# A change to a kernel

A Trainium2 kernel in raw Bass. Each change is traced through the code before it is run; then its result is given, and at the end why.

## The inputs

From the reference program:

~~~python
D_MODEL = 1024
BATCH = 1
SEQ = 256
DEPTH = 2
N_EVEN = (DEPTH + 1) // 2
N_ODD = DEPTH // 2
EPS = 1e-6
GLA_HEADS = 4
GLA_DK = 64
GLA_DV = 128
GLA_RANK = 16
GLA_TAU = 16.0
GLA_CHUNK = 64
GLA_QK = GLA_HEADS * GLA_DK
GLA_V = GLA_HEADS * GLA_DV
SWA_HEADS = 8
SWA_KV_HEADS = 2
SWA_HEAD_DIM = 64
SWA_GROUP = SWA_HEADS // SWA_KV_HEADS
WINDOW = 128
SWA_BLOCK = 128
SWA_Q = SWA_HEADS * SWA_HEAD_DIM
SWA_KV = SWA_KV_HEADS * SWA_HEAD_DIM
N_BUCKETS = 32
MAX_DISTANCE = 128
IN_SPLITS = (GLA_QK, GLA_QK, GLA_V, GLA_V, GLA_RANK, SWA_Q, SWA_KV, SWA_KV)
IN_COLS = GLA_QK + GLA_QK + GLA_V + GLA_V + GLA_RANK + SWA_Q + SWA_KV + SWA_KV
MIX_OUT = GLA_V + SWA_Q
POOL_WINDOWS = (2, 4, 8, 16)
POOL_GROUP = D_MODEL // 4
D_FF = 4 * D_MODEL
DEPTH_2 = 1
PLE_DIM = 256
MOBA_HEADS = 8
MOBA_HEAD_DIM = D_MODEL // 16
MOBA_WIDTH = MOBA_HEADS * MOBA_HEAD_DIM
MOBA_BLOCK = 256
MOBA_TOPK = 3
MOBA_Q_CHUNK = 64
RET_HEADS = 4
RET_HEAD_DIM = D_MODEL // 8
RET_CHUNK = 256
def setup_inputs(seed=0):
    out = dict(first_inputs(seed))
    for name, value in second_inputs(seed + 1).items():
        if name != "x":
            out[name + "_2"] = value
    return out
def setup_inputs(seed=0):
    import zlib
    import numpy as np
    out = dict(_drawn_inputs(seed))
    spreads = {}
    factors = {'gla_b_gate': 6.075,
     'gla_norm_w': 5.666,
     'attn_sinks': 8.0,
     'attn_norm_2': 3.161,
     'ret_norm_2': 7.448,
     'ffn_norm_2': 11.904,
     'conv_b_2': 31.371,
     'ple_norm_2': 200.0,
     'final_norm_2': 23.822,
     'p_2': 8.0,
     'w_ple_2': 8.0,
     'w_ple_gate_2': 8.0}
    for name, (base, spread) in spreads.items():
        noise = np.random.default_rng([zlib.crc32(name.encode()), seed]).standard_normal(out[name].shape)
        drawn = base * np.exp(spread * noise) if base else spread * noise
        out[name] = __import__('jax').numpy.asarray(drawn.astype(out[name].dtype))
    for name, factor in factors.items():
        out[name] = (out[name] * factor).astype(out[name].dtype)
    return out
~~~

## The kernel

This version passes the check below. Parts that the changes do not touch are left out, as marked.

~~~python
from contextlib import ExitStack
import concourse.bass as bass
from concourse import mybir
P = 128
F32 = mybir.dt.float32
F32R = mybir.dt.float32r
I32 = mybir.dt.int32
ALU = mybir.AluOpType
ACT = mybir.ActivationFunctionType
AX_X = mybir.AxisListType.X
S = 256
D = 1024
DT = D // P
COLS = 256
KT = 8
RAW = 4
FF = 4096
FF2 = 2816
F2T = FF2 // P
# ... lines 20 to 31 stand in the diff
HEADS = 8
NEG = -1e30
HANKEL = 384
POOL_PAD = 16
N_ATTN, N_OUT = 0, 9
# ... lines 37 to 43 left out
C_ID, C_ANTI, C_HOT, C_MASK, C_DIST, C_DECAY, C_CNT = 0, 128, 256, 384, 512, 768, 1792
C_ALL = C_CNT + 4 * POOL_PAD
V_NORM, V_ADAB, V_FINAL, V_ATTN2, V_FFN2, V_PLE2, V_FINAL2 = 0, 32, 128, 136, 144, 152, 160
V_RET, V_PSCALE, V_CONVB, V_GLAW, V_BGATE, V_CONVW, V_C = 168, 172, 180, 202, 203, 205, 271
# ... lines 48 to 53 left out
class Chain:
    def __init__(self, eng, sem):
        self.eng, self.sem, self.count, self.looped = eng, sem, 0, 0
    def __call__(self, ins):
        self.count += 1
        ins.then_inc(self.sem, 1)
        self.eng.wait_ge(self.sem, self.looped + self.count)
def build(nc, x, c, norm_w, ada_w, ada_b, attn_w_in, gla_w_gate, gla_b_gate, gla_norm_w, attn_sinks,
# ... lines 62 to 64 left out
    scratch = nc.dram_tensor("bias_rows", [HEADS, HANKEL], F32)
    def k_major(w):
        return w.rearrange("(t p) n -> p t n", p=P)
    w_in = k_major(attn_w_in[0])
# ... lines 69 to 78 left out
    ada = [k_major(ada_w[m // 2, m % 2]) for m in range(4)]
    ATTN_COLS = (2064, 1552, 0, 256, 1808, 512, 768, 1024, 1280)
    GLR_COL = 1536
    ctx = ExitStack()
    with ctx:
        def sb(name, shape, dt=F32, scope=ctx):
            return scope.enter_context(nc.sbuf_tensor(name, shape, dt))
        def sem(name):
            return ctx.enter_context(nc.semaphore(name))
# ... lines 88 to 92 left out
            ada_acc = sb("ada_acc", [P, 3, D], F32, loads)
# ... lines 94 to 96 left out
        X = sb("X", [P, DT, S])
        h_hi = sb("h_hi", [P, DT, S], F32R)
        h_lo = sb("h_lo", [P, DT, S], F32R)
        HN = [sb(f"HN{s}", [P, 2, S]) for s in range(2)]
# ... lines 101 to 103 left out
        rstd = sb("rstd", [P, S])
# ... lines 105 to 108 left out
        C = sb("C", [P, C_DECAY + 4 * POOL_PAD])
        V = sb("V", [P, V_ALL])
        c_silu = sb("c_silu", [P, DT])
        c_tmp = sb("c_tmp", [P, DT])
        MOD = sb("MOD", [P, 4, 3 * DT])
        GAIN = sb("GAIN", [P, 4, DT])
# ... lines 115 to 119 left out
        with ExitStack() as att:
            MIX = sb("MIX", [P, DT, S], F32, att)
            BIAS = sb("BIAS", [P, HEADS, S], F32, att)
            Q4 = sb("Q4", [P, 4, S], F32, att)
            K4 = sb("K4", [P, 4, S], F32, att)
            V4 = sb("V4", [P, 2, 512], F32, att)
            SS = sb("SS", [P, 2, 2, S], F32, att)
            PR = sb("PR", [P, 2, 2, S], F32, att)
            PT = sb("PT", [P, 2, 4, P], F32, att)
            stat = sb("stat", [P, 2, 8], F32, att)
            sinks = sb("sinks", [P, HEADS], F32, att)
            wide = sb("wide", [P, 8, 512], F32, att)
            GV = sb("GV", [P, 2, 512], F32, att)
            GG = sb("GG", [P, 4, S], F32, att)
            GE = sb("GE", [P, 4, S], F32, att)
            reset = sb("reset", [P, 2 * S], F32, att)
            ST = sb("ST", [P, HEADS_GLA, 3, P], F32, att)
            g_hi = sb("g_hi", [P, DT, 16], F32R, att)
            g_lo = sb("g_lo", [P, DT, 16], F32R, att)
            g_raw = sb("g_raw", [P, DT, 16], F32, att)
            w_gla = sb("w_gla", [16, S], F32, att)
            GL = sb("GL", [16, S], F32, att)
            rb = sb("rb", [32, HEADS], F32, att)
# ... lines 143 to 149 left out
        with ExitStack() as gated:
# ... lines 151 to 155 left out
            x_tok = sb("x_tok", [P, 2, D], F32, gated)
            orow = sb("orow", [P, 2, D], F32, gated)
            FIN2 = sb("FIN2", [P, D], F32, gated)
        relu = HN
        p_rows, p_hi, p_lo, ple = HN[0], e_hi[:, 0:2, :], e_lo[:, 0:2, :], e_rest
        SG = HN
# ... lines 162 to 168 stand in the diff
            wide[:, n, :].rearrange("p (t s) -> p t s", t=2) for n in range(8))
        RQ, RK, RG, RT = (
# ... lines 171 to 176 stand in the diff
        ident, anti = C[:, C_ID:C_ID + P], C[:, C_ANTI:C_ANTI + P]
        chunk_mask = C[:, C_MASK:C_MASK + P].bitcast(I32)
        C_CNT_AT = C_DECAY
        KET = wide[:, 3, :].rearrange("p (a s) -> p a s", a=4)
        AM = wide[:, 6:8, :].rearrange("p k (h s) -> p k h s", h=4)
# ... lines 182 to 192 left out
        def sems(*names):
            return [sem(n) for n in names]
        c_in, consts_in, vecs_in, x_in, small_in, glr_in, table_out, table_in, decay_in, p_in, out_done = sems(
            "c_in", "consts_in", "vecs_in", "x_in", "small_in", "glr_in", "table_out", "table_in", "decay_in",
# ... lines 197 to 203 stand in the diff
        a_free = sems(*(f"a_free{n}" for n in range(4)))
        down_half, down_free0, down_free1 = sems("down_half", "down_free0", "down_free1")
        dve_step, act_step, pe_step = sems("dve_step", "act_step", "pe_step")
        norm_ready, hhi_ready, h_ready, ssq_ready, rstd_ready, ms5_scaled = sems(
            "norm_ready", "hhi_ready", "h_ready", "ssq_ready", "rstd_ready", "ms5_scaled")
        e5_hi, e5_ready = sems("e5_hi", "e5_ready")
        pool_done = sem("pool_done")
        acc_clear, mod_ready, setup_ready, c_sigmoid = sems("acc_clear", "mod_ready", "setup_ready", "c_sigmoid")
        g_split, g_ready, max_ready, prob_ready, prob_scaled, mix_ready = sems(
            "g_split", "g_ready", "max_ready", "prob_ready", "prob_scaled", "mix_ready")
        z_ready, decay_ready, exp_ready, gla_ready, osq_ready, ors_ready = sems(
            "z_ready", "decay_ready", "exp_ready", "gla_ready", "osq_ready", "ors_ready")
        vt_ready, am_clear, st_first, gate_sigmoid = sems("vt_ready", "am_clear", "st_first", "gate_sigmoid")
        uhi_ready, u_ready, pool_normed, pool_shifted, pool_squared = sems(
            "uhi_ready", "u_ready", "pool_normed", "pool_shifted", "pool_squared")
        conv_ready, gelu_ready, fhi_ready, f_ready = sems("conv_ready", "gelu_ready", "fhi_ready", "f_ready")
        e6_hi, e6_ready, x_ready = sems("e6_hi", "e6_ready", "x_ready")
        phi_ready, ple_done, token_ms, token_rstd, rows_dve, rows_act = sems(
            "phi_ready", "ple_done", "token_ms", "token_rstd", "rows_dve", "rows_act")
        fin2_in, gate_half, row_ready, row_squared = sems("fin2_in", "gate_half", "row_ready", "row_squared")
# ... lines 224 to 231 left out
                take(f"turned{r}{v - 1}", 2)
            if v >= 2:
                take(f"att_out{r}{v - 2}", 3)
# ... lines 235 to 248 stand in the diff
        take_each(("sums1", 3), ("ms1", 2), ("gate1", 3),
                  ("scale2", 3), ("ms2", 2), ("shift2", 3), ("gate2", 0), ("sums3", 3), ("ms3", 2), ("gate3", 3),
                  ("ms4", 2), ("ms5", 3))
# ... lines 252 to 254 left out
        take_each(*((f"rs{h}", h % 2) for h in range(4)))
        take_each(("ro0", 2), ("ro1", 3), ("rm0", 0), ("rm1", 1), ("rv0", 2), ("rv1", 3), ("ms6", 2),
                  ("rows0", 2), ("rows1", 3), ("rows2", 2), ("ms7", 3), ("rows3", 2))
        def bank_empty(pe, name):
            bank, before = USE[name]
            if before:
                pe.wait_ge(a_free[bank], before)
            return A[bank]
        def bank_done(name, ins):
            ins.then_inc(a_full[USE[name][0]], 1)
        def bank_full(eng, name):
            bank, before = USE[name]
            eng.wait_ge(a_full[bank], before + 1)
            return A[bank]
        def bank_read(name, ins):
            ins.then_inc(a_free[USE[name][0]], 1)
# ... lines 271 to 277 stand in the diff
            return FDOWN_KT[(n - N_FDOWN) % 3] if N_FDOWN <= n < N_PLEG else KT
        block = ctx.enter_context(nc.Block())
        @block.sync
        def _(sp):
            def load(n, src, i=0):
                if n >= RAW:
                    sp.wait_ge(lo_done, n - RAW + 1 + i * 4)
                sp.dma_start(raw[n % RAW][:, 0:k_tiles(n), :], src).then_inc(raw_full[n % RAW], 16)
# ... lines 286 to 291 stand in the diff
                        (ada_b.rearrange("l s (t p) -> (l s t) p", p=P), 96, 0, 32)]
                at = 0
                for vec in (final_norm_w, attn_norm_2, ffn_norm_2, ple_norm_2, final_norm_2, ret_norm_2,
                            pool_scale, conv_b_2, gla_norm_w, gla_b_gate):
                    flat = vec if len(vec.shape) == 1 else vec.rearrange("a d -> (a d)")
                    r = flat.rearrange("(t p) -> t p", p=P)
                    rows.append((r, r.shape[0], 1, at))
                    at += r.shape[0]
# ... lines 300 to 320 stand in the diff
                for layer in range(2):
                    with sp.Fori(0, 4) as i:
                        for j in range(4):
                            load(N_UP[layer] + j, w_up1[layer][:, :, bass.ds(i * 4 * COLS + j * COLS, COLS)], i)
                    with sp.Fori(0, 4) as i:
                        for j in range(4):
                            load(N_DOWN[layer] + j,
                                 w_down1[layer][:, j * KT:(j + 1) * KT, bass.ds(i * COLS, COLS)], i)
                    if layer == 0:
                        load(N_POOL, w_pool)
                for j in range(14):
                    load(N_IN2 + j, w_in2[:, :, j * COLS:(j + 1) * COLS])
                    if j == 4:
                        sp.wait_ge(h_ready, 4 * SPLIT["n5"] + 1)
                        sp.dma_start(DECAY, shape_consts[:, C_DECAY:C_CNT].rearrange(
                            "p (h s) -> p h s", h=4)).then_inc(decay_in, 16)
                    if j == 5:
                        sp.wait_ge(h_ready, 4 * SPLIT["n5"] + 4)
                        sp.dma_start(p_rows[:, :, :], p_2[0, 0].rearrange("(k p) d -> p k d", p=P)
                                     ).then_inc(p_in, 16)
                sp.wait_ge(lo_done, N_PLE - RAW + 1)
                sp.dma_start(raw[N_PLE % RAW][:, :, :].rearrange("p (k g) n -> p k (g n)", k=2), w_ple
                             ).then_inc(raw_full[N_PLE % RAW], 16)
# ... lines 344 to 352 left out
                sp.wait_ge(e6_ready, 4)
# ... lines 354 to 359 left out
                for j in range(4):
                    load(N_PLEG + j, w_pleg[:, :, j * COLS:(j + 1) * COLS])
                for k, done in ((1, rows_dve), (0, rows_act)):
                    sp.wait_ge(done, 1)
                    sp.dma_start(out[0, k * P:(k + 1) * P, :], orow[:, k, :]).then_inc(out_done, 16)
                sp.wait_ge(out_done, 32)
        @block.gpsimd
        def _(pool):
# ... lines 368 to 386 stand in the diff
                pool.dma_start(ada_raw[ADA_SLOT[f]][:, :],
                               ada[m][:, bass.ds(i, 1), part * D:(part + 1) * D].rearrange(
                                   "p a n -> p (a n)")).then_inc(ada_full[ADA_SLOT[f]], 16)
            THIRDS = (((1, GATE), (2, SCALE), (2, SHIFT)), ((2, GATE), (3, SCALE), (3, SHIFT)))
            for q, (m, part) in enumerate(THIRDS[0]):
                pool.wait_ge(ada_used, ada_before(ADA_C + q))
                load(ADA_C + q, m, 0, part)
            bank_was_read(pool, "sums1")
            pool.memset(ada_acc[:, :, :], 0.0)
            pool.memset(late_acc[:, :, :], 0.0).then_inc(acc_clear, 1)
            with pool.Fori(1, DT) as i:
                for q, (m, part) in enumerate(THIRDS[0]):
                    pool.wait_ge(ada_used, i * 3 + (ADA_C + q - 2))
                    load_at(ADA_C + q, m, part, i)
            with pool.Fori(0, DT) as i:
                for q, (m, part) in enumerate(THIRDS[1]):
                    pool.wait_ge(ada_used, i * 3 + (ADA_D + q - 2))
                    load_at(ADA_D + q, m, part, i)
            bank_was_read(pool, "gate2")
            pool.memset(late_acc[:, GATE, :], 0.0).then_inc(acc_clear, 1)
            with pool.Fori(0, DT) as i:
                pool.wait_ge(ada_used, i + ADA_E)
                load_at(ADA_E, 3, GATE, i)
        @block.tensor
        def _(pe):
# ... lines 412 to 450 left out
            def early_block(n, u, ready, steps, norms=()):
# ... lines 452 to 454 left out
                for ks in (range(6), range(6, 8)):
                    for m in range(2):
                        cols = slice(m * P, m * P + P)
                        for k in ks:
# ... lines 459 to 462 left out
                            pe.matmul(o, wh, e_hi[:, k, :], start=m == 0 and k == 0, stop=False,
                                      skip_group_check=True)
                            pe.matmul(o, wh, e_lo[:, k, :], start=False, stop=False, skip_group_check=True)
                            last = pe.matmul(o, wl, e_hi[:, k, :], start=False, stop=k == 7,
                                             skip_group_check=True)
# ... lines 468 to 485 left out
            def mean_square(norm, squares=sq_sum):
                pe.wait_ge(ssq_ready, SQUARES[norm])
# ... lines 488 to 491 left out
            def add_sums(name, thirds, blocks):
                dst = bank_empty(pe, name)
                pe.wait_ge(ada_used, blocks)
                for n, (m, part) in enumerate(thirds):
                    for t in range(DT):
                        last = pe.matmul(dst[:, DT * n + t:DT * n + t + 1],
                                         sums_of(m, part)[:, part, t * P:(t + 1) * P],
                                         ones[:, 0:1], start=True, stop=True)
                bank_done(name, last)
# ... lines 501 to 539 left out
            bank_done("c", pe.transpose(bank_empty(pe, "c")[:, 0:DT], vrows[0:DT, 3, :], C[0:DT, C_ID:C_ID + DT]))
            def turn_x(q):
                dst = bank_empty(pe, f"x{q}")
                for t in range(2):
                    for k in range(2):
# ... lines 545 to 564 stand in the diff
                for m in range(2):
# ... lines 566 to 578 stand in the diff
            for t in range(DT):
                last = product(dst[0:16, 0:S], g_hi[:, t, :], g_lo[:, t, :], h_hi[:, t, :], h_lo[:, t, :],
                               t == 0, t == DT - 1)
            bank_done("glr", last)
            pe.wait_ge(vt_ready, 1)
            dst = bank_empty(pe, "vt")
            for k in range(2):
                last = pe.transpose(dst[:, k * P:k * P + P], VT[:, k * P:k * P + P], ident)
# ... lines 587 to 592 stand in the diff
                                 start=True, stop=True)
            bank_done("logits", last)
            pe.wait_ge(g_free[0], 1)
            pe.wait_ge(g_free[1], 1)
            scores(0, 0)
# ... lines 598 to 604 stand in the diff
            turned(0, 1)
            weighted(0, 0)
            second_half(3)
# ... lines 608 to 679 left out
            for m in range(2):
                bank_was_read(pe, f"go{m}")
                dst = bank_empty(pe, f"gm{m}")
                bank_done(f"gm{m}", pe.matmul(halves(dst), ones[:, :], OSQ[:, 2 * m:2 * m + 2, :],
                                              start=True, stop=True))
            second_half(8)
# ... lines 686 to 691 stand in the diff
            def up(layer):
                with pe.Fori(0, 4) as i:
                    for j in range(4):
# ... lines 695 to 735 left out
            add_sums("sums3", ((3, SHIFT), (3, SCALE)), ADA_E)
            dst = bank_empty(pe, "ms3")
            for g in range(4):
                pe.wait_ge(pool_squared, g + 1)
                for m in range(2):
                    last = pe.matmul(dst[:, 0:S], ones[:, :], pool_squares[g][:, m, :],
# ... lines 742 to 748 stand in the diff
                block_ready(N_IN2 + j)
                g_empty(U_IN2 + j)
                for m in range(2):
# ... lines 752 to 896 left out
        def _(dve):
            chain = Chain(dve, dve_step)
            ada_at = [0]
            def split_lo(n, i=0):
                k = k_tiles(n)
                dve.wait_ge(hi_done, n + 1 + i * 4)
                dve.tensor_tensor(w_lo[n % 2][:, 0:k, :], raw[n % RAW][:, 0:k, :],
                                  w_hi[n % 2][:, 0:k, :].bitcast(F32), ALU.subtract).then_inc(lo_done, 1)
            def ada_sum(f, m, k, part, i=0):
                if f in ADA_EARLY:
                    n = ADA_EARLY.index(f)
                    src = early[n]
                    dve.wait_ge(early_full[n], 16)
                else:
                    src = ada_raw[ADA_SLOT[f]][:, :]
                    dve.wait_ge(ada_full[ADA_SLOT[f]], 16 * ADA_LOADS[f] + i * 32)
                acc = sums_of(m, part)[:, part, :]
                if m < 2 and k == 0 and part != GATE or f == 2 * DT:
                    dve.tensor_scalar(acc, src, c_silu[:, 0:1], None, ALU.mult).then_inc(ada_used, 1)
                    return
                since = 3 if ADA_C <= f < ADA_E else 2 if ADA_B <= f < ADA_C else 1
                step = 2 if f >= ADA_E else 6
                dve.wait_ge(ada_used, f - since + 1 + i * step)
                dve.scalar_tensor_tensor(out=acc, in0=src, scalar=c_silu[:, bass.ds(i * 2 + k, 1)], in1=acc,
                                         op0=ALU.mult, op1=ALU.add).then_inc(ada_used, 1)
            def ada_next(count):
                for f in range(ada_at[0], ada_at[0] + count):
                    if f < ADA_B:
                        part, k = first_block(f)
                        ada_sum(f, 0, k, part)
                    else:
                        ada_sum(f, 1, (f - ADA_B) // 2, (SCALE, SHIFT)[f % 2])
                ada_at[0] += count
            THIRDS = (((1, GATE), (2, SCALE), (2, SHIFT)), ((2, GATE), (3, SCALE), (3, SHIFT)))
            def ada_pair(layer, n, i):
                m, part = THIRDS[layer][n % 3]
                ada_sum((ADA_C, ADA_D)[layer] + n, m, n // 3, part, i)
            def thirds(name, m, first, count):
                at = 3 * DT * m + DT * first
                src = bank_full(dve, name)
                bank_read(name, dve.tensor_tensor(
                    MOD[:, :, :].rearrange("p m n -> p (m n)")[:, at:at + DT * count], src[:, 0:DT * count],
                    V[:, V_ADAB + at:V_ADAB + at + DT * count], ALU.add))
                bank_was_read(dve, name)
            def factor(m):
                return dve.scalar_tensor_tensor(out=GAIN[:, m, :], in0=MOD[:, m, DT:2 * DT], scalar=1.0,
                                                in1=V[:, DT * m:DT * (m + 1)], op0=ALU.add, op1=ALU.mult)
            def modulation(m):
                thirds(f"sums{m}", m, SHIFT, 2)
                factor(m).then_inc(mod_ready, 1)
                dve.wait_ge(mod_ready, {1: 1, 3: 2}[m])
            ssq = [0]
            def add_squares(t, first):
# ... lines 950 to 956 left out
                dve.wait_ge(ssq_ready, ssq[0])
# ... lines 958 to 977 left out
            def residual_tile(phase, n, g, m, gate, i=0):
# ... lines 979 to 985 left out
                if gate is None:
                    part = HN[0][:, m, :]
                    dve.tensor_tensor(part, A[m][:, 0:S], rstd[:, :], ALU.mult).then_inc(free, 1)
# ... lines 989 to 1004 left out
            def low_pair(split, p, src, position=None, shift=None):
                position = p if position is None else position
                dve.wait_ge(hhi_ready, 4 * SPLIT[split] + position + 1)
                hi = h_hi[:, 2 * p:2 * p + 2, :].bitcast(F32)
                if shift is None:
                    ins = dve.tensor_tensor(h_lo[:, 2 * p:2 * p + 2, :], src, hi, ALU.subtract)
                else:
                    for m in range(2):
                        ins = dve.scalar_tensor_tensor(out=h_lo[:, 2 * p + m, :], in0=src[:, m, :],
                                                       scalar=shift[:, 2 * p + m:2 * p + m + 1],
                                                       in1=hi[:, m, :], op0=ALU.add, op1=ALU.subtract)
                ins.then_inc(h_ready, 1)
            def norm(split, k, gain, shift=None, roots=rstd, before_last=None):
                dve.wait_ge(rstd_ready, k + 1)
                for p in range(5):
                    if p < 4:
                        if p >= 2:
                            dve.wait_ge(h_ready, 4 * SPLIT[split] + p - 1)
                        if p == 3 and before_last:
                            before_last()
                        for m in range(2):
                            t = 2 * p + m
                            ins = dve.scalar_tensor_tensor(out=HN[p % 2][:, m, :], in0=X[:, t, :],
                                                           scalar=gain[:, t:t + 1], in1=roots[:, :],
                                                           op0=ALU.mult, op1=ALU.mult)
                        ins.then_inc(norm_ready, 1)
                    if p >= 1:
                        dve.wait_ge(norm_ready, 4 * NORMED[split] + p)
                        low_pair(split, p - 1, HN[(p - 1) % 2][:, :, :], shift=shift)
# ... lines 1034 to 1079 left out
            dve.memset(t8[:, :], NEG).then_inc(setup_ready, 1)
            dve.wait_ge(setup_ready, 1)
            chain(dve.memset(reset[:, :].rearrange("p (c j) -> p c j", j=64)[:, :, 0:1], 0.0))
            dve.wait_ge(c_sigmoid, 1)
            src = bank_full(dve, "c")
# ... lines 1085 to 1119 stand in the diff
                                           op1=ALU.subtract))
            chain(dve.tensor_scalar(GZ, GZ, 1.0 / 16.0, None, ALU.mult))
# ... lines 1122 to 1132 stand in the diff
            dve.wait_ge(g_free[3], 1)
            dve.tensor_tensor(GQ, GQ, EB, ALU.mult)
            dve.tensor_tensor(KE, GK, KE, ALU.mult)
            dve.tensor_tensor(GK, GK, ENB, ALU.mult).then_inc(gla_ready, 1)
            scaled(0, 3)
            ada_next(2)
            split_lo(6)
# ... lines 1140 to 1193 left out
            def gated_out(m):
                mix = MIX[:, 2 * m:2 * m + 2, :]
                dve.tensor_tensor(mix, mix, GG[:, 2 * m:2 * m + 2, :], ALU.mult).then_inc(mix_ready, 1)
                dve.wait_ge(mix_ready, m + 1)
            gate_of(0)
# ... lines 1199 to 1204 stand in the diff
                low_pair("mix0", m, MIX[:, 2 * m:2 * m + 2, :], position=2 + m)
            split_lo(10)
            for j in range(4):
                residual_pair(N_OUT + j, 9 + j, 2 * j, MOD[:, 0, 2 * DT:], squares=j < 3)
                if j < 3:
                    split_lo(N_OUT + j + 2)
                    ada_next(1)
# ... lines 1212 to 1269 left out
            dve.wait_ge(rstd_ready, 3)
# ... lines 1271 to 1281 left out
            for g in range(5):
                if g < 4:
# ... lines 1284 to 1300 left out
                    dve.tensor_tensor(hn[:, :, 0:POOL_PAD], head, H[:, tiles, POOL_PAD:2 * POOL_PAD],
                                      ALU.subtract).then_inc(norm_ready, 1)
                if g >= 1:
                    dve.wait_ge(norm_ready, 4 * NORMED["pool"] + g)
# ... lines 1305 to 1314 left out
            dve.wait_ge(rstd_ready, 5)
            bank_read("ms5", dve.tensor_tensor(ln_ms5[:, :], src[:, 0:S], rstd[:, :], ALU.mult))
            bank_was_read(dve, "ms5")
            dve.tensor_tensor(ln_ms5[:, :], ln_ms5[:, :], rstd[:, :], ALU.mult).then_inc(ms5_scaled, 1)
            dve.wait_ge(rstd_ready, 6)
# ... lines 1320 to 1437 left out
            for g in range(4):
# ... lines 1439 to 1446 left out
                dve.wait_ge(hhi_ready, 4 * SPLIT["n7"] + g + 1)
# ... lines 1448 to 1453 left out
            for j in range(4):
                cols = slice(j * COLS, (j + 1) * COLS)
                for k in range(2):
                    gate = SG[j % 2][:, k, :]
# ... lines 1458 to 1473 left out
        def _(act):
            chain = Chain(act, act_step)
            def split_hi(n, i=0):
                k = k_tiles(n)
                act.wait_ge(raw_full[n % RAW], 16 * (n // RAW + 1) + i * 16)
                if n >= 2:
                    act.wait_ge(block_used, n - 1 + i * 4)
                act.activation(w_hi[n % 2][:, 0:k, :], raw[n % RAW][:, 0:k, :], ACT.Copy
                               ).then_inc(hi_done, 1)
            def root(norm):
                src = bank_full(act, f"ms{norm}")
                bank_read(f"ms{norm}", act.activation(ln_ms[:, :], src[:, 0:S], ACT.Ln, bias=eps6[:, 0:1],
                                                      scale=1.0 / D))
                bank_was_read(act, f"ms{norm}")
                act.activation(rstd[:, :], ln_ms[:, :], ACT.Exp, scale=-0.5).then_inc(rstd_ready, 1)
            def high_norm(split, shift=None, before_last=None):
                for p in range(4):
                    if p == 3 and before_last is not None:
                        split_hi(before_last)
                    act.wait_ge(norm_ready, 4 * NORMED[split] + p + 1)
                    src = HN[p % 2]
                    if shift is None:
                        ins = act.activation(h_hi[:, 2 * p:2 * p + 2, :], src[:, :, :], ACT.Copy)
                    else:
                        for m in range(2):
                            t = 2 * p + m
                            ins = act.activation(h_hi[:, t, :], src[:, m, :], ACT.Identity,
                                                 bias=shift[:, t:t + 1])
                    ins.then_inc(hhi_ready, 1)
            def high_mix(p):
                act.activation(h_hi[:, 2 * p:2 * p + 2, :], MIX[:, 2 * p:2 * p + 2, :], ACT.Copy
                               ).then_inc(hhi_ready, 1)
            def leave(n, u, dst, scale=1.0):
                act.wait_ge(block_used, n + 1)
                act.activation(dst, halves(G[u % 4]), ACT.Copy, scale=scale).then_inc(g_free[u % 4], 1)
# ... lines 1509 to 1518 left out
            def probs(r, v):
                hp, keys = v // 2, S if v % 2 else P
                act.wait_ge(max_ready, ATT_UNITS * r + v + 1)
                for e in range(2):
# ... lines 1523 to 1526 left out
                    ins = act.activation(PR[:, v % 2, e, 0:keys], SS[:, v % 2, e, 0:keys], ACT.Exp,
                                         bias=nm, accum_out=stat[:, v % 2, 4 + e:5 + e])
# ... lines 1529 to 1538 left out
            def head_roots(names, eps, roots):
                for m, name in enumerate(names):
                    src = bank_full(act, name)
                    bank_read(name, act.activation(roots[m], halves(src), ACT.Ln, bias=eps[:, 0:1],
                                                   scale=1.0 / P))
                for m, name in enumerate(names):
                    bank_was_read(act, name)
                    act.activation(roots[m], roots[m], ACT.Exp, scale=-0.5).then_inc(ors_ready, 1)
            src = bank_full(act, "c")
            act.activation(c_tmp[:, :], src[:, 0:DT], ACT.Sigmoid).then_inc(c_sigmoid, 1)
            act.preload_act_table_set(ROOTS)
            for q in range(4):
# ... lines 1551 to 1565 stand in the diff
            act.activation(K4[:, 0, :], G[0][:, 0:S], ACT.Copy)
            act.activation(K4[64:128, 1, :], G[0][0:64, 0:S], ACT.Copy)
            act.activation(K4[0:64, 1, :], G[0][64:128, 0:S], ACT.Copy).then_inc(g_free[0], 1)
            split_hi(2)
            src = bank_full(act, "glr")
            bank_read("glr", act.activation(GL[:, :], src[0:16, 0:S], ACT.Copy))
            src = bank_full(act, "vt")
# ... lines 1573 to 1578 left out
            for m in range(2):
                act.activation(GZ[:, m, :], halves(src)[:, m, :], ACT.Identity,
                               bias=V[:, V_BGATE + m:V_BGATE + m + 1])
            for m in range(2):
                ins = act.activation(GA[:, m, :], halves(src)[:, m, :], ACT.Abs,
                                     bias=V[:, V_BGATE + m:V_BGATE + m + 1])
# ... lines 1585 to 1587 left out
            act.activation(GA, GA, ACT.Ln, bias=one[:, 0:1]).then_inc(z_ready, 1)
# ... lines 1589 to 1595 left out
            for m in range(2):
                for ch in range(4):
                    toks = slice(ch * 64, ch * 64 + 64)
                    ins = act.activation(KE[:, m, toks], GB[:, m, toks], ACT.Exp, scale=-1.0,
                                         bias=GB[:, m, ch * 64 + 63:ch * 64 + 64])
# ... lines 1601 to 1646 left out
            act.activation(GE[:, 0:2, :], GG[:, 0:2, :], ACT.Sigmoid).then_inc(gate_sigmoid, 1)
            prob_turned(0, 7)
            act.wait_ge(block_used, 9)
            act.activation(GE[:, 2:4, :], halves(G[0]), ACT.Sigmoid).then_inc(gate_sigmoid, 1)
# ... lines 1651 to 1665 left out
            act.activation(sq[:, :, :], X[:, 6:8, :], ACT.Square).then_inc(ssq_ready, 1)
# ... lines 1667 to 1670 left out
            def mlp(layer):
                start = chain.count
                with act.Fori(0, 4) as i:
                    chain.looped = i * 4
                    for j in range(4):
# ... lines 1676 to 1683 left out
                        act.activation(u_hi[:, bass.ds(i * 8 + 2 * j, 2), :], relu[j % 2][:, :, :],
                                       ACT.Copy).then_inc(uhi_ready, 1)
                chain.looped, chain.count = 0, start + 16
                with act.Fori(0, 4) as i:
                    for j in range(4):
                        if layer and j == 3:
                            for m in range(2):
                                act.wait_ge((down_free0, down_free1)[m], i + 7)
                                at = bass.ds(i * 2 + m, 1)
                                act.activation(e_hi[:, at, :].rearrange("p a s -> p (a s)"),
                                               X[:, at, :].rearrange("p a s -> p (a s)"), ACT.Identity,
                                               scale=gain5[:, at]).then_inc(e5_hi, 1)
# ... lines 1696 to 1699 left out
            for g in range(4):
                act.wait_ge(pool_normed, g + 1)
                for t in (2 * g, 2 * g + 1):
                    ins = act.activation(pad[0][:, t, POOL_PAD:], pad[0][:, t, POOL_PAD:], ACT.Identity,
                                         bias=MOD[:, 2, t:t + 1])
                ins.then_inc(pool_shifted, 1)
            for g in range(4):
                act.wait_ge(norm_ready, 4 * NORMED["pool"] + g + 1)
# ... lines 1708 to 1818 left out
            def gate(j, k):
# ... lines 1820 to 1826 left out
                act.activation(SG[j % 2][:, k, :], G[u % 4][:, 0:COLS], ACT.Sigmoid,
                               scale=t_rstd7[:, k:k + 1]).then_inc(g_free[u % 4], 1)
# ... lines 1829 to 1899 left out
~~~

## The check

Each version is built for the chip and then run in the instruction-level simulator with its race detector on. The run must end, and the outputs must be finite and agree with the reference within bounds. A version can fail by a data race, a semaphore race, a deadlock, NaN or inf, wrong values, a read of memory that it has not written, or a refusal by the build. The simulator fills memory that was never written with NaN and refuses most reads of bytes that still belong to an earlier tile. The race detector takes semaphore waits and drains, with what follows from them, as order. Queue order serves between TensorE's matmuls and transposes, except in the row-tile case below; on another engine it does not order a compute instruction's write after an earlier compute instruction's read, whatever the distance. It also counts as data races, when nothing orders them, two engines on one PSUM bank and 32-partition quadrant, reads included; two matmuls from different row tiles of one tiling mode into one bank and quadrant; and two Pool instructions in which different Q7 cores both read or both write the same 16 partitions, the cores being counted from each operand's start partition. A wait on an engine's compute instruction covers its earlier compute instructions. Most reads of SBUF or PSUM bytes last written under another tensor's name are refused, padding included.

## Change 1, to the kernel above

~~~diff
--- before.py
+++ after.py
@@ -20,12 +20,12 @@
 EPS = 1e-6
 GN_EPS = 1e-5
 def first_block(t):
-    return (1, 0, 2)[t // DT], t % DT
+    return (1, 2)[t // DT], t % DT
 SHIFT, SCALE, GATE = 0, 1, 2
-ADA_B, ADA_C, ADA_D, ADA_E = 24, 40, 64, 88
-ADA_EARLY = (3, 4, 5, 6, 7, 8, 19, 20)
-ADA_SLOT = [1 if f >= ADA_E else f % 3 for f in range(96)]
-ADA_LOADS = [sum(ADA_SLOT[e] == ADA_SLOT[f] and e not in ADA_EARLY for e in range(f + 1)) for f in range(96)]
+ADA_B, ADA_C, ADA_D, ADA_E, ADA_ALL = 16, 32, 56, 80, 88
+ADA_EARLY = (3, 4, 5, 6, 7, 11, 12)
+ADA_SLOT = [1 if f >= ADA_E else f % 3 for f in range(ADA_ALL)]
+ADA_LOADS = [sum(ADA_SLOT[e] == ADA_SLOT[f] and e not in ADA_EARLY for e in range(f + 1)) for f in range(ADA_ALL)]
 def ada_before(f):
     return max(e for e in range(f) if ADA_SLOT[e] == ADA_SLOT[f] and e not in ADA_EARLY) + 1
 HEADS_GLA = 4
@@ -162,7 +162,11 @@
         pool_squares = (sq_sum, sq, *HN)
         ln_ms5, rstd5 = sq[:, 0, :], sq[:, 1, :]
         early = [raw[1 + n // 2][:, 4 * (n % 2):4 * (n % 2) + 4, :].rearrange("p k n -> p (k n)")
-                 for n in range(6)] + [b[:, :, :].rearrange("p t s -> p (t s)") for b in (GE, GG)]
+                 for n in range(5)] + [b[:, :, :].rearrange("p t s -> p (t s)") for b in (GE, GG)]
+        shift_w = [b[:, :, :].rearrange("p t s -> p (t s)") for b in (Q4, K4, V4, GV)] + [
+            PT[:, :, :, :].rearrange("p a b s -> p (a b s)"),
+            wide[:, 4:6, :].rearrange("p a b -> p (a b)"), wide[:, 6:8, :].rearrange("p a b -> p (a b)"),
+            SS[:, :, :, :].rearrange("p a b s -> p (a b s)")]
         def sums_of(m, part):
             return late_acc if m == 3 or (m, part) == (2, GATE) else ada_acc
         GQ, GK, GZ, GA, GB, EB, ENB, KE = (
@@ -171,6 +175,7 @@
             wide[:, 2 * n:2 * n + 2, :].rearrange("p a b -> p (a b)").rearrange("p (t s) -> p t s", t=4)
             for n in range(4))
         x_rows = wide[:, 0:4, :].rearrange("p (k a) b -> p k (a b)", k=2)
+        HN0 = wide[:, 0:4, :].rearrange("p a (t s) -> p (a t) s", t=2)
         hankel = MIX
         t8 = SS[0:HEADS, :, :, :].rearrange("p a b s -> p (a b s)")[:, 0:HANKEL]
         vrows = PR[:, 0, :, :].rearrange("p a s -> p (a s)").rearrange("p (n s) -> p n s", n=4)
@@ -197,7 +202,9 @@
             "p_in", "out_done")
         raw_full = sems(*(f"raw_full{n}" for n in range(RAW)))
         ada_full = sems(*(f"ada_full{n}" for n in range(3)))
-        early_full = sems(*(f"early_full{n}" for n in range(8)))
+        early_full = sems(*(f"early_full{n}" for n in range(7)))
+        shift_full = sems(*(f"shift_full{n}" for n in range(DT)))
+        rb_in = sem("rb_in")
         hi_done, lo_done, block_used, ada_used = sems("hi_done", "lo_done", "block_used", "ada_used")
         g_free = sems(*(f"g_free{n}" for n in range(4)))
         a_full = sems(*(f"a_full{n}" for n in range(4)))
@@ -235,14 +242,13 @@
         def take_each(*names):
             for name, bank in names:
                 take(name, bank)
-        take_each(("c", 1), ("vecs", 0), ("table", 1), ("x0", 2), ("x1", 3), ("x2", 0), ("x3", 1),
-                  ("ms0", 2), ("scale0", 3), ("flip0", 1), ("flip1", 2), ("flip2", 3), ("flip3", 0),
-                  ("shift0", 1))
+        take_each(("c", 1), ("table", 0), ("shift0", 3), ("x0", 2), ("x1", 1), ("x2", 0), ("x3", 2), ("vecs", 1),
+                  ("ms0", 0), ("flip0", 2), ("flip1", 1), ("flip2", 0), ("flip3", 2), ("scale0", 1))
         S0, T0, V0 = ([f"{name}0{v}" for v in range(ATT_UNITS)] for name in ("scores", "turned", "att_out"))
         for bank, names in (
                 (0, (S0[0], S0[2], S0[4], S0[6], "go0", "gm0")),
                 (1, (S0[1], S0[3], "gs0", S0[5], S0[7], "gm1")),
-                (2, ("glr", "gate0", *T0[0:3], "kend", *T0[3:5], "ds0", T0[5], "go1", *T0[6:8])),
+                (2, ("glr", *T0[0:3], "kend", *T0[3:5], "ds0", T0[5], "go1", *T0[6:8], "gate0")),
                 (3, ("vt", "logits", *V0[0:2], "gs1", *V0[2:4], "ds1", "ds2", *V0[4:8]))):
             for name in names:
                 take(name, bank)
@@ -271,7 +277,6 @@
         def bank_was_read(eng, name):
             bank, before = USE[name]
             eng.wait_ge(a_free[bank], before + 1)
-        THIRD = {"shift": SHIFT, "scale": SCALE, "gate": GATE}
         SPLIT = {"n0": 0, "mix0": 1, "n1": 2, "pool": 3, "n3": 4, "n5": 5, "mix1": 6, "n7": 7}
         NORMED = {"n0": 0, "n1": 1, "pool": 2, "n3": 3, "n5": 4}
         def k_tiles(n):
@@ -286,6 +291,7 @@
             with nc.allow_non_contiguous_dma(reason="weight blocks"):
                 sp.dma_start(C[:, 0:C_DECAY], shape_consts[:, 0:C_DECAY]).then_inc(consts_in, 16)
                 sp.dma_start(vrows[0:DT, 3, :], c[0].rearrange("(t p) -> t p", p=P)).then_inc(c_in, 16)
+                sp.dma_start(rb[:, :], rel_bias).then_inc(rb_in, 16)
                 sp.dma_start(x_rows, x[0].rearrange("(k p) d -> p k d", p=P)).then_inc(x_in, 16)
                 sp.dma_start(C[:, C_DECAY:], shape_consts[:, C_CNT:C_ALL]).then_inc(small_in, 16)
                 rows = [(norm_w.rearrange("l s (t p) -> (l s t) p", p=P), 32, 0, 0),
@@ -300,21 +306,20 @@
                 rows.append((conv_w_2[0].rearrange("j (t p) -> (j t) p", p=P), 3 * F2T, 2, 0))
                 for r, count, slot, at in rows:
                     sp.dma_start(vrows[at:at + count, slot, :], r).then_inc(vecs_in, 16)
-                sp.dma_start(rb[:, :], rel_bias).then_inc(small_in, 16)
+                bank_was_read(sp, "table")
+                sp.dma_start(scratch.ap(), t8[:, :]).then_inc(table_out, 16)
                 sp.dma_start(w_gla[:, :], gla_w_gate[0]).then_inc(small_in, 16)
                 sp.dma_start(sinks[:, :], bass.AP(attn_sinks.tensor, attn_sinks.offset, [[0, P], [1, HEADS]])
                              ).then_inc(small_in, 16)
                 sp.dma_start(g_raw[:, :, :], w_in[:, :, GLR_COL:GLR_COL + 16]).then_inc(glr_in, 16)
-                bank_was_read(sp, "table")
-                sp.dma_start(scratch.ap(), t8[:, :]).then_inc(table_out, 16)
-                load(N_ATTN, w_in[:, :, ATTN_COLS[0]:ATTN_COLS[0] + COLS])
                 sp.wait_ge(table_out, 16)
-                sp.wait_ge(ada_used, 10)
                 sp.dma_start(hankel[:, :, :],
                              bass.AP(scratch, 0, [[1, P], [HANKEL, HEADS], [1, S]])).then_inc(table_in, 16)
+                load(N_ATTN, w_in[:, :, ATTN_COLS[0]:ATTN_COLS[0] + COLS])
+                sp.wait_ge(shift_full[DT - 2], 16)
                 for j, col in enumerate(ATTN_COLS[1:], 1):
                     if j < RAW:
-                        sp.wait_ge(ada_used, (14, 16, 16)[j - 1])
+                        sp.wait_ge(ada_used, (5, 7, 8)[j - 1])
                     load(N_ATTN + j, w_in[:, :, col:col + COLS])
                 for j in range(4):
                     load(N_OUT + j, w_out1[:, :, j * COLS:(j + 1) * COLS])
@@ -368,19 +373,31 @@
             def load(f, m, k, part):
                 pool.dma_start(ada_raw[ADA_SLOT[f]][:, :], ada[m][:, k, part * D:(part + 1) * D]).then_inc(
                     ada_full[ADA_SLOT[f]], 16)
-            for f in range(3 * DT):
+            def load_first(f):
                 part, k = first_block(f)
                 if f in ADA_EARLY:
                     n = ADA_EARLY.index(f)
                     pool.dma_start(early[n], ada[0][:, k, part * D:(part + 1) * D]).then_inc(early_full[n], 16)
-                    continue
-                if f >= 9:
+                    return
+                if f >= 3:
                     pool.wait_ge(ada_used, ada_before(f))
                 load(f, 0, k, part)
+            def load_shift(k):
+                pool.dma_start(shift_w[k], ada[0][:, k, SHIFT * D:(SHIFT + 1) * D]).then_inc(shift_full[k], 16)
+            for scales, shifts in (((0, 1), (0,)), ((2, 3), (1,)), ((4, 5), (2,)), ((6, 7), (3, 4, 5, 6, 7))):
+                for f in scales:
+                    load_first(f)
+                for k in shifts:
+                    if k == DT - 1:
+                        pool.wait_ge(table_out, 16)
+                    load_shift(k)
+            pool.wait_ge(raw_full[1], 16)
+            for f in range(DT, ADA_B):
+                load_first(f)
             for f in range(ADA_B, ADA_C):
                 pool.wait_ge(ada_used, ada_before(f))
                 load(f, 1, (f - ADA_B) // 2, (SCALE, SHIFT)[f % 2])
-                if f == 28:
+                if f == ADA_B + 4:
                     bank_was_read(pool, "kend")
                     pool.memset(AM, 0.0).then_inc(am_clear, 1)
             def load_at(f, m, part, i):
@@ -545,20 +562,28 @@
                         last = pe.transpose(dst[:, t * S + k * P:t * S + k * P + P],
                                             x_rows[:, k, (2 * q + t) * P:(2 * q + t + 1) * P], ident)
                 bank_done(f"x{q}", last)
+            shift_dst = bank_empty(pe, "shift0")
+            def shift_tile(k):
+                pe.wait_ge(shift_full[k], 16)
+                for t in range(DT):
+                    last = pe.matmul(shift_dst[:, t:t + 1], shift_w[k][:, t * P:(t + 1) * P],
+                                     c_silu[:, k:k + 1], start=k == 0 and t == 0, stop=k == DT - 1,
+                                     skip_group_check=True)
+                return last
+            pe.wait_ge(rb_in, 16)
+            bank_done("table", pe.matmul(bank_empty(pe, "table")[0:HEADS, 0:P], rb[:, :],
+                                         C[0:32, C_HOT:C_HOT + P], start=True, stop=True))
+            bank_was_read(pe, "c")
             pe.wait_ge(x_in, 16)
-            turn_x(0)
-            turn_x(1)
+            for q in range(4):
+                turn_x(q)
+            shift_tile(0)
             pe.wait_ge(vecs_in, 16 * 13)
             dst = bank_empty(pe, "vecs")
             for slot, count, at in ((0, P, 0), (1, 77, 128), (2, 3 * F2T, V_CONVW)):
                 last = pe.transpose(dst[:, at:at + count], vrows[0:count, slot, :],
                                     C[0:count, C_ID:C_ID + count])
             bank_done("vecs", last)
-            pe.wait_ge(small_in, 64)
-            bank_done("table", pe.matmul(bank_empty(pe, "table")[0:HEADS, 0:P], rb[:, :],
-                                         C[0:32, C_HOT:C_HOT + P], start=True, stop=True))
-            turn_x(2)
-            turn_x(3)
             dst = bank_empty(pe, "ms0")
             for q in range(4):
                 pe.wait_ge(ssq_ready, q + 1)
@@ -566,13 +591,18 @@
                     last = pe.matmul(dst[:, 0:S], ones[:, :], pool_squares[q][:, m, :],
                                      start=q == 0 and m == 0, stop=q == 3 and m == 1)
             bank_done("ms0", last)
-            add_sums("scale0", ((0, SCALE),), DT)
+            shift_tile(1)
             pe.wait_ge(table_in, 16)
             for q in range(4):
                 dst = bank_empty(pe, f"flip{q}")
                 bank_done(f"flip{q}", pe.matmul(halves(dst), anti, hankel[:, 2 * q:2 * q + 2, :],
                                                 start=True, stop=True))
-            add_sums("shift0", ((0, SHIFT),), 2 * DT)
+            shift_tile(2)
+            shift_tile(3)
+            add_sums("scale0", ((0, SCALE),), DT)
+            for k in range(4, DT):
+                last = shift_tile(k)
+            bank_done("shift0", last)
             feature_block(0, 0, split="n0")
             pe.wait_ge(g_ready, 1)
             dst = bank_empty(pe, "glr")
@@ -587,6 +617,7 @@
             bank_done("vt", last)
             feature_block(1, 1)
             bank_was_read(pe, "glr")
+            pe.wait_ge(small_in, 48)
             dst = bank_empty(pe, "logits")
             for m in range(2):
                 last = pe.matmul(dst[:, m * S:m * S + S], w_gla[:, m * P:m * P + P], GL[:, :],
@@ -598,7 +629,6 @@
             first_half(2)
             scores(0, 1)
             second_half(2)
-            add_sums("gate0", ((0, GATE),), ADA_B)
             scores(0, 2)
             first_half(3)
             turned(0, 0)
@@ -686,6 +716,7 @@
             turned(0, 7)
             weighted(0, 6)
             weighted(0, 7)
+            add_sums("gate0", ((0, GATE),), ADA_B)
             for j in range(4):
                 feature_block(N_OUT + j, 9 + j, split="mix0" if j == 0 else None,
                               order=(4, 5, 6, 7, 0, 1, 2, 3))
@@ -742,7 +773,7 @@
                                      start=g == 0 and m == 0, stop=g == 3 and m == 1)
             bank_done("ms3", last)
             up(1)
-            add_sums("gate3", ((3, GATE),), 96)
+            add_sums("gate3", ((3, GATE),), ADA_ALL)
             down(1)
             early_block(N_IN2, U_IN2, e5_ready, (2, 4, 6, 8), ((4,), (5, HN[1])))
             for j in (1, 2):
@@ -1085,35 +1116,43 @@
             ins = dve.tensor_tensor(c_silu[:, :], c_tmp[:, :], src[:, 0:DT], ALU.mult)
             bank_read("c", ins)
             bank_was_read(dve, "c")
-            ada_next(5)
+            src = bank_full(dve, "table")
+            bank_read("table", dve.tensor_copy(t8[:, P:2 * P], src[0:HEADS, 0:P]))
+            ada_next(4)
             src = bank_full(dve, "vecs")
             bank_read("vecs", dve.tensor_copy(V[:, 0:V_C], src[:, 0:V_C]))
-            src = bank_full(dve, "table")
-            bank_read("table", dve.tensor_copy(t8[:, P:2 * P], src[0:HEADS, 0:P]))
             bank_was_read(dve, "vecs")
             dve.tensor_tensor(final_sq[:, :], V[:, V_FINAL:V_FINAL + DT], V[:, V_FINAL:V_FINAL + DT], ALU.mult)
             dve.tensor_tensor(gain5[:, :], V[:, V_FINAL:V_FINAL + DT], V[:, V_ATTN2:V_ATTN2 + DT], ALU.mult)
-            ada_next(7)
+            ada_next(4)
             dve.wait_ge(g_split, 1)
             dve.tensor_tensor(g_lo[:, :, :], g_raw[:, :, :], g_hi[:, :, :].bitcast(F32), ALU.subtract
                               ).then_inc(g_ready, 1)
+            split_lo(0)
             thirds("scale0", 0, SCALE, 1)
-            factor(0)
-            split_lo(0)
-            ada_next(4)
+            chain(factor(0))
+            ssq[0] = 4
+            dve.wait_ge(rstd_ready, 1)
+            for p in range(4):
+                for t in (2 * p, 2 * p + 1):
+                    ins = dve.scalar_tensor_tensor(out=HN0[:, t, :], in0=X[:, t, :], scalar=GAIN[:, 0, t:t + 1],
+                                                   in1=rstd[:, :], op0=ALU.mult, op1=ALU.mult)
+                ins.then_inc(norm_ready, 1)
             thirds("shift0", 0, SHIFT, 1)
-            ssq[0] = 4
-            norm("n0", 0, GAIN[:, 0, :], MOD[:, 0, 0:DT])
+            for p in range(4):
+                dve.wait_ge(norm_ready, p + 1)
+                low_pair("n0", p, HN0[:, 2 * p:2 * p + 2, :], shift=MOD[:, 0, 0:DT])
             split_lo(1)
             ada_next(3)
             split_lo(2)
-            ada_next(5)
+            ada_next(2)
             for q in range(4):
                 bank_was_read(dve, f"flip{q}")
-            dve.wait_ge(small_in, 64)
+            dve.wait_ge(small_in, 48)
             biased(0, 0)
             split_lo(3)
             scaled(0, 0)
+            ada_next(1)
             biased(0, 1)
             dve.wait_ge(z_ready, 1)
             chain(dve.scalar_tensor_tensor(out=GZ, in0=GZ, scalar=0.0, in1=GA, op0=ALU.min,
@@ -1122,11 +1161,10 @@
             dve.tensor_tensor_scan(wide[:, 4, :], reset[:, :], wide[:, 2, :], 0.0, ALU.mult, ALU.add
                                    ).then_inc(decay_ready, 1)
             scaled(0, 1)
-            thirds("gate0", 0, GATE, 1)
             biased(0, 2)
             split_lo(4)
             scaled(0, 2)
-            ada_next(1)
+            ada_next(3)
             biased(0, 3)
             split_lo(5)
             dve.wait_ge(exp_ready, 1)
@@ -1199,6 +1237,7 @@
             gated_out(0)
             low_pair("mix0", 2, MIX[:, 4:6, :], position=0)
             gate_of(1)
+            thirds("gate0", 0, GATE, 1)
             low_pair("mix0", 3, MIX[:, 6:8, :], position=1)
             gated_out(1)
             for m in range(2):
@@ -1551,15 +1590,19 @@
                 src = bank_full(act, f"x{q}")
                 act.activation(pool_squares[q][:, :, :], halves(src), ACT.Square).then_inc(ssq_ready, 1)
                 bank_read(f"x{q}", act.activation(X[:, 2 * q:2 * q + 2, :], halves(src), ACT.Copy))
-            act.wait_ge(glr_in, 16)
-            act.activation(g_hi[:, :, :], g_raw[:, :, :], ACT.Copy).then_inc(g_split, 1)
-            split_hi(0)
             root(0)
             for q in range(4):
                 src = bank_full(act, f"flip{q}")
                 bank_read(f"flip{q}", act.activation(BIAS[:, 2 * q:2 * q + 2, :], halves(src), ACT.Copy))
+            act.wait_ge(glr_in, 16)
+            act.activation(g_hi[:, :, :], g_raw[:, :, :], ACT.Copy).then_inc(g_split, 1)
+            split_hi(0)
             bank_was_read(act, "shift0")
-            high_norm("n0", MOD[:, 0, 0:DT])
+            for p in range(4):
+                act.wait_ge(norm_ready, p + 1)
+                for t in (2 * p, 2 * p + 1):
+                    ins = act.activation(h_hi[:, t, :], HN0[:, t, :], ACT.Identity, bias=MOD[:, 0, t:t + 1])
+                ins.then_inc(hhi_ready, 1)
             split_hi(1)
             act.wait_ge(block_used, 1)
             act.activation(VT, G[0][:, S:2 * S], ACT.Copy).then_inc(vt_ready, 1)
~~~

### Trace

1. The hunks in order.
- Constants: `first_block` maps f 0..7 to scale and 8..15 to gate. ADA_B/C/D/E become 16/32/56/80, and slots and counts are rebuilt.
- Views: five `early` views on raw plus GE and GG; new `shift_w` on Q4, K4, V4, GV, PT, wide[4:8], SS; new `HN0` on wide[0:4].
- Semaphores: 7 `early_full`, 8 `shift_full`, `rb_in`.
- Banks: new order; `shift0` on bank 3 first; `gate0` last on bank 2.
- SP: rel_bias moved earlier, table store earlier, new waits on `ada_used`.
- Pool: scale and shift loads interleaved, then gate loads.
- PE: `shift_tile` sums the shift by matmul; table, x, vecs reordered; gate0 moved late.
- DVE: `ada_next` counts changed, n0 norm through HN0, gate0 read late.
- ACT: flips before the split; n0 high half from HN0.

2. Do `early` slots and SP agree? ADA_EARLY is (3,4,5,6,7,11,12). Blocks 3,4 go to raw[1], 5,6 to raw[2], 7 to raw[3], 11 to GE, 12 to GG. SP waits `ada_used` (5, 7, 8) before loading raw[1..3], which is one past the last block in each. These values fit.

3. Do Pool slots fit? Blocks 0,1,2 take slots 0,1,2. For f=8, slot 2, the non-early predecessor is 2, so `ada_before(8)` = 3, and ADA_LOADS[8] = 2, so DVE waits 32. In the Fori at ADA_C=32, block 32+3i+q reuses the slot of three blocks before and waits for that index plus one, `i * 3 + (ADA_C + q - 2)`. At ADA_E=80, the last user of slot 1 is 79, and the wait is 80+i. All close.

4. Are `shift_w` bytes free? Each view holds 1024 fp32 per partition. SS also holds t8; `if k == DT - 1: pool.wait_ge(table_out, 16)` puts block 7 after t8's store, and that store follows DVE's copy through `bank_was_read(sp, "table")`. Later writes to K4 by ACT follow feature_block(0), which PE issues after shift_tile(7); a wait on a PE compute instruction covers PE's earlier compute instructions. AM's memset waits for `kend`, later still.

5. Does the shift accumulation hold? `start=k == 0 and t == 0` is set on one matmul in bank 3. The Trainium skill's PSUM page says that start clears the bits of the whole bank on the quadrants written, and later matmuls overwrite where the bit is clear and add where it is set. So k=0, t=1..7 overwrite and k=1..7 add. Bank 3 takes `vt` only after shift0. `bank_was_read(pe, "c")` covers c_silu. The columns come out as required.

6. Bank order on PE: c(1), table(0), x0(2), x1(1 after c), x2(0 after table), x3(2 after x0), vecs(1 after x1), ms0(0 after x2), flips 2, 1, 0, 2, then scale0(1 after flip1). PE issues them in that order, with shift tiles on bank 3 between. gate0 comes after turned(0,7) on bank 2. No inversion appears.

7. Can the start deadlock? Pool's shift 7 needs table_out, which needs PE's table (rb_in) and DVE's copy, and that copy precedes `ada_next(4)`. Pool's `raw_full[1]` wait needs SP past shift_full[6] and `ada_used` 5, and all eight scale loads need no gate block. DVE's split_lo(0) needs ACT's split_hi(0) after the flips, whose hankel load needs table_out only. No cycle in the printed lines.

8. HN0 over x_rows: DVE writes HN0 after bank_full("scale0"), which PE signals after all turns. X is covered by `rstd_ready` 1. ACT waits norm_ready p+1 and, for the shift, `bank_was_read(act, "shift0")`. The next ACT write into wide[2] follows `logits`, after feature_block(0, split="n0"). Ordered. small_in now counts three loads (constants, w_gla, sinks), 48, as the waits say.

9. `ada_next` totals: 4+4 consumes 0..7 (all scale); then 3 (8,9,10), 2 (11,12), 1 (13), 3 (14,15,16): 17, with 15 left to ADA_C=32. The old 5+7+4+3+5+1 = 25 left 15 to 40. Totals agree.

10. Which block starts each accumulator? The unchanged line in `ada_sum` is `if m < 2 and k == 0 and part != GATE or f == 2 * DT:`, and only that branch writes `acc` without reading it.
- f=0: m=0, k=0, SCALE, true; ada_acc[:, 1, :] is written.
- f=1..7: add to it.
- f=8: first_block(8) = (2, 0), so part is GATE, k=0. `part != GATE` is false and 8 is not 2*DT = 16. Not taken.
Formerly the gate's first block was f=16, which `f == 2 * DT` named. Now 16 is ADA_B, m=1, SCALE, k=0, which the first clause already takes.

11. So f=8 waits `ada_used` 8 (already met by scale) and runs `scalar_tensor_tensor(out=acc, in0=src, scalar=..., in1=acc, op1=ALU.add)` with acc = `sums_of(0, GATE)[:, 2, :]`, which is ada_acc because only m=3 and (2, GATE) use late_acc. Was that third written before? The Pool memset `ada_acc[:, :, :]` stands after `bank_was_read(pool, "sums1")`, much later, and f=0..7 write only part 1. Shift no longer touches ada_acc for m=0. DVE lines 1034 to 1079 are left out; the old f==16 case overwrote this third, so no zeroing was needed there. In the printed lines nothing writes it first.

12. Consequence: the first DVE instruction of `ada_next(3)` reads 1024 never-written words per partition. Left to run, the NaN fill would pass through f=9..15, the gate0 sums and MOD into the residual. The read comes first, on every schedule, before any output.

13. Weighing: slots, banks, overlays and waits close; the one fault is the gate accumulator's missing first write, because the index test stayed at 2*DT while the block moved to DT. The forecast is a read of unwritten memory, with NaN as its visible follow-on and the nearest alternative label.

Verdict before the run: it reads memory that it has not written, or goes out of bounds (chance of passing: 4 in 100).

### Result

The version read memory that it had not written, or went out of bounds.

~~~text
RuntimeError: Attempt to read data for sbuf tensor ada_acc (id: 17) accessed memory that's uninitialized
~~~

## Trying a fix

Step 10 of the trace found this fault: the test `f == 2 * DT` still names block 16, while `first_block(8)` is now the gate's first block. The `ada_acc` of the message is the accumulator whose GATE third block 8 reads as `in1`. The test has to name `DT`.

~~~diff
--- before.py
+++ after.py
@@ -943,5 +943,5 @@
                     dve.wait_ge(ada_full[ADA_SLOT[f]], 16 * ADA_LOADS[f] + i * 32)
                 acc = sums_of(m, part)[:, part, :]
-                if m < 2 and k == 0 and part != GATE or f == 2 * DT:
+                if m < 2 and k == 0 and part != GATE or f == DT:
                     dve.tensor_scalar(acc, src, c_silu[:, 0:1], None, ALU.mult).then_inc(ada_used, 1)
                     return
~~~

Block 8 now writes the GATE third of `ada_acc` by `tensor_scalar` before blocks 9 to 15 add to it, and block 16 is still taken by the first clause. The branch makes the same single increment of `ada_used`, so no count moves. Later gate blocks have f of at least 32 and cannot match. The risk is a second fault that the early stop hid, in the overlays on `wide`, the moved bank order or the waits in left-out lines. Chance of passing: 77 in 100.

The patched version passed the check.

The run bears out the cause: with block 8 overwriting the gate third of `ada_acc` before blocks 9 to 15 add to it, no unwritten memory was read, and none of the second faults that the forecast feared showed; the patched version was not run on a chip. The patch cures the fault and adds no wait. It gives up no overlap and no part of the change, and the printed code shows no other place to mend.

## Why change 1 failed

An accumulator must be written before it is read. The rule comes from the stated check and from `ada_sum`, where one branch writes `acc` without reading it. Before the change the first gate block was f = 16, exactly the index that `2 * DT` named, so it overwrote its third.

A chip would be harmed too, by the code: the add folds whatever the bytes hold into the gate sums, which are wrong unless those bytes happen to be zero.

The trace in hindsight. Steps 10 and 11 decided it, and they hold.

Step 11 rested partly on left-out lines, inferring that no zeroing stands there; the message, which names `ada_acc` but no third, and the pass with only block 8's branch changed settle together that none covers this read. Step 8's view of what next overwrites `HN0` also rested on partly printed code. The failing run stopped too early to settle the overlay, bank and deadlock doubts of steps 2 to 8; the patched version differs in that one test alone and passed, which supports closing them in the simulator.

To carry over. When blocks that feed accumulators are renumbered, evaluate every unchanged index test such as `f == 2 * DT` at the new first block of each accumulator, and confirm that this block overwrites, or that the accumulator was zeroed before it adds, as the memsets on Pool do for the later sums.
